# Bidirectional gated delta-rule and windowed attention layer with routed experts

A Trainium2 kernel in Tile, and a series of changes to it. Each change is traced through the code, then its result is given.

The kernel normalises and transposes the input into `h_hi` and `h_lo`, an F32R split that `mm3` multiplies with three matmuls per product. Twelve projections pass through `dn_conv` and `dn_turn`, while `decay` and `chunk_mats` build the per-chunk matrices from `de` and store them in `SA_d`. A blocked triangular inversion produces `T_d`, and a scan over 16 chunks runs the forward and backward directions on the two halves of the partitions. Attention, the output projection, the router and the gathered experts follow. Pools with tagged slots hold the tiles, and the framework derives the waits between engines from the recorded reads and writes of each tile, apart from a few manual dependencies such as those in `load_w`.

## The inputs

The reference program's inputs, by name, type and shape:

~~~text
x: float32 [1, 1024, 1024]
ln1_g: float32 [1, 1024]
w_in: float32 [1, 1024, 3600]
attn_q_norm_g: float32 [1, 64]
attn_k_norm_g: float32 [1, 64]
attn_rpb: float32 [1, 8, 15, 31]
attn_out_norm_g: float32 [1, 512]
dn_conv_w: float32 [1, 5, 1536]
dn_a_log: float32 [1, 2, 4]
dn_dt_bias: float32 [1, 2, 4]
dn_out_norm_g: float32 [1, 128]
w_out: float32 [1, 1024, 1024]
ln2_g: float32 [1, 1024]
router_group_w: float32 [1, 1024, 8]
router_group_b: float32 [1, 8]
router_expert_w: float32 [1, 1024, 64]
router_expert_b: float32 [1, 64]
expert_w_gate: float32 [1, 64, 1024, 256]
expert_w_up: float32 [1, 64, 1024, 256]
expert_w_down: float32 [1, 64, 256, 1024]
~~~

## The kernel

This version passes the check below. Parts that the changes do not touch are left out, as marked.

~~~python
from contextlib import ExitStack
import concourse.bass as bass
import concourse.tile as tile
from concourse import mybir
from concourse.masks import make_identity
from concourse._compat import with_exitstack
F32 = mybir.dt.float32
F32R = mybir.dt.float32r
I32 = mybir.dt.int32
U32 = mybir.dt.uint32
AF = mybir.ActivationFunctionType
OP = mybir.AluOpType
BF16 = mybir.dt.bfloat16
AX = mybir.AxisListType
PSUM = bass.MemoryType.PSUM
DRAM = bass.MemoryType.DRAM
P = 128
S = 1024
D = 1024
NT = S // P
NK = D // P
AH, AD = 8, 64
DH, DD = 4, 128
CH = 64
NCH = S // CH
EPS = 1e-6
NEG = -1.0e30
CAP = 64
OOB = 65536.0
KC0 = (0, 8, 24, 32)
@with_exitstack
def tile_layer(ctx, tc, a, out):
    nc = tc.nc
    pe, act, dve, pool, sp = nc.tensor, nc.scalar, nc.vector, nc.gpsimd, nc.sync
    cst = ctx.enter_context(tc.tile_pool(name="cst", bufs=1))
    dram = ctx.enter_context(tc.tile_pool(name="scr", bufs=1, space=DRAM))
    ident = cst.tile([P, P], F32, name="ident")
    make_identity(nc, ident)
    mhalf = cst.tile([P, 32], F32, name="mhalf")
    pool.memset(mhalf, -0.5)
    def rsqrt(dst, src):
        n = src.shape[1]
        pool.tensor_tensor(dst, src, mhalf[:, :n], op=OP.pow)
    mix = ExitStack()
    psF = mix.enter_context(tc.tile_pool(name="psF", bufs=3, space=PSUM))
    prj = ExitStack()
    hpool = prj.enter_context(tc.tile_pool(name="hpool", bufs=1))
    h_hi = hpool.tile([P, NK, S], F32R, name="h_hi")
    h_lo = hpool.tile([P, NK, S], F32R, name="h_lo")
    lng = ExitStack()
    dnp = lng.enter_context(tc.tile_pool(name="dnp", bufs=1, side="right"))
    qkT = dnp.tile([P, DH, NCH, 2 * CH], F32, name="qkT")
    wpl = prj.enter_context(tc.tile_pool(name="wpl", bufs=2))
    psP = ExitStack()
    psB = psP.enter_context(tc.tile_pool(name="psB", bufs=5, space=PSUM, side="right"))
    def load_split(src, cols):
        hi = wpl.tile([P, NK, 256], F32R, name="w_hi")[:, :, :cols]
        lo = wpl.tile([P, NK, 256], F32R, name="w_lo")[:, :, :cols]
        for k in range(0, NK, 2):
            raw = wpl.tile([P, 2, 256], F32, name="w_raw")[:, :, :cols]
            sp.dma_start(raw, src[:, k:k + 2])
            act.activation(hi[:, k:k + 2], raw, AF.Copy)
            dve.tensor_sub(lo[:, k:k + 2], raw, hi[:, k:k + 2].bitcast(F32))
        return hi, lo
    def mm3(dst, st, mv):
        n = len(st)
        for i in range(n):
            (sh, sl), (mh, ml) = st[i], mv[i]
            pe.matmul(dst, sh, mh, start=(i == 0), stop=False)
            pe.matmul(dst, sh, ml, start=False, stop=False)
            pe.matmul(dst, sl, mh, start=False, stop=(i == n - 1))
    e0 = ExitStack()
    xp = e0.enter_context(tc.tile_pool(name="xp", bufs=8, side="right"))
    xs = e0.enter_context(tc.tile_pool(name="xs", bufs=2, side="right"))
    ln1 = cst.tile([P, NK], F32, name="ln1")
    ss = cst.tile([P, 3, NT], F32, name="ss")
    hn = []
    for t in range(NT):
        xt = xp.tile([P, D], F32, name="xt")
        (sp if t % 2 == 0 else act).dma_start(xt, a["x"][t * P:(t + 1) * P, :])
        if t == 3:
            act.dma_start(ln1, a["ln1"])
        hn.append(xt)
    for t in range(NT):
        xt = hn[t]
        sq = xs.tile([P, D], F32, name="sq")
        if t % 2 == 0:
            act.activation(sq, xt, AF.Square, accum_out=ss[:, 0, t:t + 1])
        else:
            dve.tensor_tensor_reduce(sq, xt, xt, 1.0, 0.0, op0=OP.mult, op1=OP.add, accum_out=ss[:, 0, t:t + 1])
        dve.tensor_scalar(ss[:, 1, t:t + 1], ss[:, 0, t:t + 1], 1.0 / D, EPS, op0=OP.mult, op1=OP.add)
        rsqrt(ss[:, 2, t:t + 1], ss[:, 1, t:t + 1])
        dve.tensor_scalar(xt, xt, ss[:, 2, t:t + 1], None, op0=OP.mult)
        if t % 4 == 3:
            t0 = t - 3
            for k in range(NK):
                pt = psB.tile([P, 4, P], F32, name="pB")
                for j in range(4):
                    pe.transpose(pt[:, j, :], hn[t0 + j][:, k * P:(k + 1) * P], ident)
                hi = h_hi[:, k, t0 * P:(t0 + 4) * P]
                pf = pt.rearrange("p a b -> p (a b)")
                act.activation(hi, pf, AF.Copy, scale=ln1[:, k:k + 1])
                dve.scalar_tensor_tensor(h_lo[:, k, t0 * P:(t0 + 4) * P], pf, ln1[:, k:k + 1], hi.bitcast(F32),
                                         op0=OP.mult, op1=OP.subtract)
    e0.close()
    onesm = cst.tile([P, P], F32, name="onesm")
    pool.memset(onesm, 1.0)
    blk = dnp.tile([P, 2, 64], F32, name="blk")
# ... lines 109 to 111 left out
    sel = dnp.tile([P, 2, P], F32, name="sel")
# ... lines 113 to 115 left out
    tri = dnp.tile([P, 2, 64], F32, name="tri")
# ... lines 117 to 121 left out
    ag = dnp.tile([P, 2, DH], F32, name="ag")
# ... lines 123 to 125 left out
    convw = dnp.tile([P, 12, 5], F32, name="convw")
    act.dma_start(convw, a["convw"])
    qkg = cst.tile([P, 2], F32, name="qkg")
# ... lines 129 to 131 left out
    cv = dnw.enter_context(tc.tile_pool(name="cv", bufs=2))
    nat = dnw.enter_context(tc.tile_pool(name="nat", bufs=2))
    dabT = cv.tile([64, S], F32, name="acc")
    whi, wlo = load_split(a["w_dab"], 64)
    for n in range(2):
        pd = psF.tile([P, 512], F32, name="pA")
        mm3(pd[:64, :], [(whi[:, k, :], wlo[:, k, :]) for k in range(NK)],
            [(h_hi[:, k, n * 512:(n + 1) * 512], h_lo[:, k, n * 512:(n + 1) * 512]) for k in range(NK)])
        act.activation(dabT[:, n * 512:(n + 1) * 512], pd[:64, :], AF.Copy)
    step = lambda d, n: n if d == 0 else NCH - 1 - n
    gt = dnp.tile([P, 10, NCH, DH], F32, name="gt")
    X, T1, T2, BETA, G, GC, EGC, DL, C1, C2 = (gt[:, i] for i in range(10))
    egl = dnp.tile([P, 2, NCH, DH], F32, name="egl")
    nE = dnp.tile([P, NCH, DH], F32, name="nE")
    def gates():
        pg = psB.tile([P, 512], F32, name="pB")
        pgv = pg[:, :128].rearrange("p (n c) -> p n c", c=8)
        for n in range(NCH):
            for d in range(2):
                pe.matmul(pgv[d * 64:(d + 1) * 64, step(d, n), :], dabT[d * 32:d * 32 + 8, n * CH:(n + 1) * CH],
                          ident[d * 32:d * 32 + 8, d * 32:d * 32 + 8], start=True, stop=True)
        bc = lambda v: v[:, None, :].to_broadcast([P, NCH, DH])
        act.activation(T1, pgv[:, :, 4:8], AF.Exp, scale=-1.0)
# ... lines 155 to 174 left out
        pc = psB.tile([P, 512], F32, name="pB")
        pcv = pc[:, :256].rearrange("p (c n h) -> p c n h", c=4, h=DH)
        pe.matmul(pc[:, 0:64], tri.rearrange("p a b -> p (a b)"), Gf, start=True, stop=True)
        pe.matmul(pc[:, 64:128], blk.rearrange("p a b -> p (a b)"), Gf, start=True, stop=True)
        for d in range(2):
            pe.matmul(pc[:, 128 + d * 64:192 + d * 64], sel[:, d, :], Gf, start=True, stop=True)
        act.activation(GC, pcv[:, 0], AF.Copy)
        act.activation(egl, pcv[:, 2:4], AF.Exp)
        dve.tensor_tensor(DL, pcv[:, 1], GC, op=OP.subtract)
# ... lines 184 to 186 left out
    k_d = dram.tile([S, DH, DD], F32, name="k_d")
    v_d = dram.tile([S, DH, DD], F32, name="v_d")
    SA_d = dram.tile([P, NCH, DH, 2, CH], F32, name="SA_d")
    kq = cst.tile([P, 4, NT, DH], F32, name="kq")
    cq = cst.tile([P, 3, NT, DH], F32, name="cq")
    KSS, QSS, NK1, RK = (kq[:, i] for i in range(4))
    def dn_mm(m, wsp):
        whi, wlo = (v[:, :, (m % 2) * P:(m % 2) * P + P] for v in wsp)
        raw = cv.tile([P, S + 4], F32, name="raw")
        pool.memset(raw[:, 0:2], 0.0)
        pool.memset(raw[:, S + 2:S + 4], 0.0)
        for n in range(2):
            pd = psF.tile([P, 512], F32, name="pA")
            mm3(pd, [(whi[:, k, :], wlo[:, k, :]) for k in range(NK)],
                [(h_hi[:, k, n * 512:(n + 1) * 512], h_lo[:, k, n * 512:(n + 1) * 512]) for k in range(NK)])
            act.activation(raw[:, 2 + n * 512:2 + (n + 1) * 512], pd, AF.Copy)
        return raw
    def dn_conv(m, raw):
        sec, h = divmod(m, 4)
        acc = cv.tile([P, S], F32, name="acc")
        act.activation(acc, raw[:, 0:S], AF.Copy, scale=convw[:, m, 0:1])
        for t in range(1, 5):
            dve.scalar_tensor_tensor(acc, raw[:, t:t + S], convw[:, m, t:t + 1], acc, op0=OP.mult, op1=OP.add)
        act.activation(acc, acc, AF.Silu)
        if sec < 2:
            pool.tensor_copy(qkT[:, h, :, sec * CH:(sec + 1) * CH], acc.rearrange("p (n c) -> p n c", c=CH))
        return acc
    def dn_turn(m, dst):
        sec, h = divmod(m, 4)
        for t in range(0, NT, 4):
            pt = psB.tile([P, 4, P], F32, name="pB")
            for j in range(4):
                pe.transpose(pt[:, j, :], dst[:, (t + j) * P:(t + j + 1) * P], ident)
            if sec < 2:
                sq = nat.tile([P, 4, P], F32, name="sq")
                act.activation(sq, pt, AF.Square)
                dve.tensor_reduce((KSS, QSS)[sec][:, t:t + 4, h], sq, axis=AX.X, op=OP.add)
            if sec != 1:
                nt = nat.tile([P, 4, P], F32, name="nt")
                if sec == 0:
                    act.activation(nt, pt, AF.Copy)
                else:
                    dve.tensor_tensor(nt, pt, NK1[:, t:t + 4, h, None].to_broadcast([P, 4, P]), op=OP.mult)
                pool.dma_start((k_d, v_d)[sec // 2].rearrange("(t p) h e -> p t h e", p=P)[:, t:t + 4, h], nt)
    dec = ExitStack()
    dcp = dec.enter_context(tc.tile_pool(name="dcp", bufs=1, side="right"))
    dc2 = dec.enter_context(tc.tile_pool(name="dc2", bufs=2, side="right"))
    de = dcp.tile([P, NCH, DH, CH], F32, name="de")
    gc_d = dram.tile([NCH * DH, P], F32, name="gc_d")
    def gc_rows():
        pt = psB.tile([P, 512], F32, name="pB")
        pe.transpose(pt[:64, :P], GC.rearrange("p n h -> p (n h)"), ident)
        gT = dcp.tile([64, P], F32, name="gT")
        act.activation(gT, pt[:64, :P], AF.Copy)
        pool.dma_start(gc_d, gT)
        for n in range(0, NCH, 8):
            for d in range(2):
                src = gc_d[n * DH:(n + 8) * DH, d * 64:(d + 1) * 64][None].to_broadcast([64, 8 * DH, CH])
                pool.dma_start(de[d * 64:(d + 1) * 64, n:n + 8].rearrange("p n h c -> p (n h) c"), src)
    def decay(n):
        gcb = GC[:, n:n + 2, :].rearrange("p n h -> p (n h)")[:, :, None].to_broadcast([P, 8, CH])
        dn = de[:, n:n + 2].rearrange("p n h c -> p (n h) c")
        dve.tensor_tensor(dn, dn, gcb, op=OP.subtract)
        pool.affine_select(dn[0:64], dn[0:64], pattern=[[0, 8], [1, CH]], compare_op=OP.is_ge, fill=NEG,
                           base=0, channel_multiplier=-1)
        pool.affine_select(dn[64:128], dn[64:128], pattern=[[0, 8], [-1, CH]], compare_op=OP.is_ge, fill=NEG,
                           base=0, channel_multiplier=1)
        act.activation(dn, dn, AF.Exp)
    def norm_head(m):
        sec, h = divmod(m, 4)
        if sec == 0:
            dve.tensor_scalar(KSS[:, :, h], KSS[:, :, h], EPS, None, op0=OP.add)
            rsqrt(RK[:, :, h], KSS[:, :, h])
            dve.tensor_tensor(NK1[:, :, h], KSS[:, :, h], RK[:, :, h], op=OP.mult)
        elif sec == 1:
            dve.tensor_scalar(cq[:, 0, :, h], QSS[:, :, h], EPS, float(DD), op0=OP.add, op1=OP.mult)
            rsqrt(cq[:, 1, :, h], cq[:, 0, :, h])
            dve.reciprocal(cq[:, 2, :, h], cq[:, 0, :, h])
    def norms():
        prk = psB.tile([P, 512], F32, name="pB")
        rkv = prk[:, :64].rearrange("p (n h) -> p n h", h=DH)
        rkr = dc2.tile([P, NT, DH], F32, name="rkr")
        for t in range(NT):
            pool.tensor_copy(rkr[:, NT - 1 - t], RK[:, t])
        rk2 = rkv.rearrange("p (t b) h -> p t b h", b=2)
        for b in range(2):
            idb = ident[:, b * 64:b * 64 + 64]
            pe.matmul(rk2[0:64, :, b], idb, RK, start=True, stop=True)
            pe.matmul(rk2[64:128, :, 1 - b], idb, rkr, start=True, stop=True)
        dve.tensor_tensor(C2, BETA, rkv, op=OP.mult)
        dve.tensor_tensor(C1, C2, rkv, op=OP.mult)
        dve.tensor_tensor(DL, DL, C1, op=OP.mult)
    def chunk_mats(n):
        dve.tensor_tensor(de[:, n:n + 2], de[:, n:n + 2], C1[:, n:n + 2, :, None].to_broadcast([P, 2, DH, CH]), op=OP.mult)
        cm = dc2.tile([P, 2, DH, 2, CH], F32, name="cm")
        for j in range(2):
            pG = psB.tile([P, DH, 2, CH], F32, name="pB")
            for hh in range(DH):
                for d in range(2):
                    kq_c = qkT[:, hh, step(d, n + j)]
                    pe.matmul(pG[d * 64:(d + 1) * 64, hh], kq_c[:, 0:CH], kq_c, start=True, stop=True)
            dve.tensor_tensor(cm[:, j], pG, de[:, n + j, :, None, :].to_broadcast([P, DH, 2, CH]), op=OP.mult)
        pool.dma_start(SA_d[:, n:n + 2], cm)
    last = None
    for m in range(12):
        if m % 2 == 0:
            wsp = load_split(a["w_dn"][m // 2], 256)
        raw = dn_mm(m, wsp)
        if m == 0:
            gates()
            gc_rows()
        if last is not None:
            dn_turn(m - 1, last)
            norm_head(m - 1)
        last = dn_conv(m, raw)
        if 1 <= m < 9:
            decay(2 * (m - 1))
# ... lines 304 to 311 left out
    npool = prj.enter_context(tc.tile_pool(name="npool", bufs=2, reuse_waits="tile"))
    z_d = dram.tile([S, DH * DD], F32, name="z_d")
    av_d = dram.tile([S, AH * AD], F32, name="av_d")
    q_d = dram.tile([2, P, 2, 2, 2, S // 2], F32, name="q_d")
    kk_d = dram.tile([2, P, 2, 2, S], F32, name="kk_d")
    border = (2, 3, 0, 1, 6, 4, 7, 5)
    def nat_mm(tp, wsp):
        pd = psF.tile([P, 2, 256], F32, name="pA")
        for j in range(2):
            tk = slice((2 * tp + j) * P, (2 * tp + j + 1) * P)
            mm3(pd[:, j], [(h_hi[:, k, tk], h_lo[:, k, tk]) for k in range(NK)],
                [(wsp[0][:, k, :], wsp[1][:, k, :]) for k in range(NK)])
        return pd
    def nat_out(b, tp, pd):
        kind, half = divmod(b, 2)
        ev = npool.tile([P, 2, 256], F32, name="ev")
        act.activation(ev, pd, AF.Copy)
        dst = (z_d, av_d)[kind][tp * 256:(tp + 1) * 256, half * 256:(half + 1) * 256]
        act.dma_start(dst.rearrange("(j p) c -> p j c", p=P), ev)
    def nat_norm(pd):
        pv = pd.rearrange("p j (h e) -> p (j h) e", e=AD)
        qn = npool.tile([P, 8, AD], F32, name="qn")
        rs = npool.tile([P, 3, 8], F32, name="rsn")
        act.activation(qn, pv, AF.Square)
        dve.tensor_reduce(rs[:, 0], qn, axis=AX.X, op=OP.add)
        dve.tensor_scalar(rs[:, 1], rs[:, 0], 1.0 / AD, EPS, op0=OP.mult, op1=OP.add)
        rsqrt(rs[:, 2], rs[:, 1])
        dve.tensor_tensor(qn, pv, rs[:, 2, :, None].to_broadcast([P, 8, AD]), op=OP.mult)
        return qn
    def nat_turn(b, tp, qn):
        kind, half = divmod(b, 2)
        pt = psF.tile([P, 2, 2, P], F32, name="pA")
        for j in range(2):
            for c in range(2):
                dst = pt[:, c, j]
                if kind == 2:
                    dst = pt[:, c].rearrange("p j t -> p (j t)").rearrange("p (w r x) -> p r w x", w=4, r=4)[:, 2 * j:2 * j + 2]
                pe.transpose(dst, qn[:, j * 4 + c * 2:j * 4 + c * 2 + 2].rearrange("p h e -> p (h e)"), ident)
        gain = qkg[:, kind - 2:kind - 1]
        pf = pt.rearrange("p c j t -> p c (j t)")
        ev = npool.tile([P, 2, 2, 256], F32, name="ev2")
        act.activation(ev[:, 0].bitcast(F32R), pf, AF.Copy, scale=gain)
        dve.scalar_tensor_tensor(ev[:, 1], pf, gain, ev[:, 0], op0=OP.mult, op1=OP.subtract)
        if kind == 3:
            pool.dma_start(kk_d[half].rearrange("p i c t -> p (i c) t")[:, :, tp * 256:(tp + 1) * 256],
                           ev.rearrange("p i c t -> p (i c) t"))
        else:
            dst = q_d[half, :, tp // 2].rearrange("p i c (w y) -> p (i c w) y", w=4)
            pool.dma_start(dst[:, :, tp % 2 * 64:tp % 2 * 64 + 64], ev.rearrange("p i c (w y) -> p (i c w) y", w=4))
    ws = {b: load_split(a["w_nat"][b], 256) for b in border[:2]}
    scn = ExitStack()
    X_d = dram.tile([2, P, 2, 32, 32], F32, name="X_d")
    T_d = dram.tile([P, NCH, DH, CH], F32, name="T_d")
    NH = NCH * DH
    Sv = SA_d.rearrange("(d b r) n h s (e c) -> s d b e (n h) r c", d=2, b=2, e=2)[0]
    inv = ExitStack()
    cbp = inv.enter_context(tc.tile_pool(name="cbp", bufs=1, side="right"))
    cb = cbp.tile([P, NH, 32], F32, name="cb")
    pool.dma_start(cb[0:32], Sv[0, 0, 1].rearrange("m r c -> r m c"))
    pool.dma_start(cb[96:128], Sv[1, 1, 0].rearrange("m r c -> r m c"))
    with tc.tile_pool(name="sy", bufs=1, side="right") as sy:
        sa = sy.tile([P, 2, 32, 32], F32, name="sa")
        sf = sy.tile([P, 2, 32, 32], F32, name="sf")
        xt = sy.tile([P, 2, 32, 32], F32, name="xt")
        tmp = sy.tile([P, 512], F32, name="tmp")
        for b in range(2):
            pool.dma_start(sf[0:64, b], Sv[0, b, b])
            pool.dma_start(sa[64:128, b], Sv[1, b, b])
        act.activation(sa[0:64], sf[0:64].rearrange("p b j i -> p b i j"), AF.Copy)
        pool.memset(xt, 0.0)
        pool.memset(xt.rearrange("p b c r -> p b (c r)")[:, :, 0:1024:33], 1.0)
        for j in range(31):
            shape = [P, 2, j + 1, 31 - j]
            tv = tmp[:, :2 * (j + 1) * (31 - j)].rearrange("p (b c i) -> p b c i", b=2, c=j + 1)
            dve.tensor_tensor(tv, sa[:, :, None, j + 1:32, j].to_broadcast(shape),
                              xt[:, :, 0:j + 1, j:j + 1].to_broadcast(shape), op=OP.mult)
            xv = xt[:, :, 0:j + 1, j + 1:32]
            dve.tensor_tensor(xv, xv, tv, op=OP.subtract)
        act.activation(sf, xt.rearrange("p b c r -> p b r c"), AF.Copy)
        pool.dma_start(X_d[0], xt)
        act.dma_start(X_d[1], sf)
    with tc.tile_pool(name="ty", bufs=1, side="right") as ty:
        TT = ty.tile([P, NH, CH], F32, name="TT")
        XdT = ty.tile([P, NH, 32], F32, name="XdT")
        wt = ty.tile([P, NH, 32], F32, name="wt")
        pool.memset(TT[32:64, :, 0:32], 0.0)
        pool.memset(TT[64:96, :, 32:64], 0.0)
        for m0, m1 in ((0, 16), (16, 64)):
            for d in range(2):
                for b in range(2):
                    p0 = d * 64 + b * 32
                    pool.dma_start(TT[p0:p0 + 32, m0:m1, b * 32:b * 32 + 32],
                                   X_d[d, d * 64 + m0:d * 64 + m1, b].rearrange("m p q -> p m q"))
                    sp.dma_start(XdT[p0:p0 + 32, m0:m1], X_d[1 - d, d * 64 + m0:d * 64 + m1, b].rearrange("m p q -> p m q"))
        for g in range(4):
            ms = range(g * 16, g * 16 + 16)
            gs = slice(g * 16, g * 16 + 16)
            pw = psB.tile([P, 16, 32], F32, name="pB")
            for m in ms:
                pe.matmul(pw[32:64, m % 16], cb[0:32, m], XdT[0:32, m], start=True, stop=True)
                pe.matmul(pw[64:96, m % 16], cb[96:128, m], XdT[96:128, m], start=True, stop=True)
            act.activation(wt[32:64, gs], pw[32:64], AF.Copy)
            dve.tensor_copy(wt[64:96, gs], pw[64:96])
            px = psB.tile([P, 16, 32], F32, name="pB")
            for m in ms:
                pe.matmul(px[0:32, m % 16], wt[32:64, m], TT[32:64, m, 32:64], start=True, stop=True)
                pe.matmul(px[96:128, m % 16], wt[64:96, m], TT[64:96, m, 0:32], start=True, stop=True)
            act.activation(TT[0:32, gs, 32:64], px[0:32], AF.Copy, scale=-1.0)
            dve.tensor_scalar(TT[96:128, gs, 0:32], px[96:128], -1.0, None, op0=OP.mult)
            pool.dma_start(T_d[:, g * 4:g * 4 + 4], TT[:, gs].rearrange("p (n h) c -> p n h c", h=DH))
    inv.close()
    psP.close()
    on_d = dram.tile([2, S, DH * DD], F32, name="on_d")
    sc1 = scn.enter_context(tc.tile_pool(name="sc1", bufs=1, side="right"))
    sc2 = scn.enter_context(tc.tile_pool(name="sc2", bufs=2, side="right"))
    psK = scn.enter_context(tc.tile_pool(name="psK", bufs=1, space=PSUM, side="right"))
    hf = [slice(d * 64, d * 64 + 64) for d in range(2)]
    atb = [sc1.tile([P, 2, DH, 2, CH], F32, name=f"at{i}") for i in range(2)]
    wb = [sc1.tile([P, DH, 2, DD], F32, name=f"w{i}") for i in range(2)]
# ... lines 431 to 434 left out
    for n in range(NCH):
        ch = [slice(step(d, n) * CH, step(d, n) * CH + CH) for d in range(2)]
        kn = sc2.tile([P, DH, DD], F32, name="kn")
        vn = sc2.tile([P, DH, DD], F32, name="vn")
        at, w = atb[n % 2], wb[n % 2]
        for d in range(2):
            sp.dma_start(at[hf[d], 1, :, d], T_d[hf[d], n])
            sp.dma_start(vn[hf[d]], v_d[ch[d]])
        for d in range(2):
            sp.dma_start(kn[hf[d]], k_d[ch[d]])
            sp.dma_start(at[hf[d], 0, :, d], SA_d[hf[d], n, :, 1])
        kd = sc2.tile([P, DH, DD], F32, name="kd")
        pool.tensor_tensor(kd, kn, DL[:, n, :, None].to_broadcast([P, DH, DD]), op=OP.mult)
        if n == 0:
            r = vn
        else:
            r = sc2.tile([P, DH, DD], F32, name="r")
            pk = [psK.tile([P, DH, DD], F32, name=f"pk{d}") for d in range(2)]
            for h in range(DH):
                for d in range(2):
                    pe.matmul(pk[d][:, h], qkT[:, h, step(d, n)], st[:, h, d], start=True, stop=True)
                for d in range(2):
                    dve.scalar_tensor_tensor(r[hf[d], h], pk[d][hf[0], h], nE[hf[d], n, h:h + 1], vn[hf[d], h],
                                             op0=OP.mult, op1=OP.add)
        pw = psK.tile([P, DH, DD], F32, name="pw")
        for h in range(DH):
            pe.matmul(pw[:, h], at[:, 1, h], r[:, h], start=True, stop=True)
            if h % 2 == 1:
                act.activation(w[hf[0], h - 1:h + 1, 0], pw[hf[0], h - 1:h + 1], AF.Copy)
                dve.tensor_copy(w[hf[1], h - 1:h + 1, 1], pw[hf[1], h - 1:h + 1])
        wc = sc2.tile([P, DH, DD], F32, name="wc")
        act.activation(wc, pw, AF.Copy)
        if n < NCH - 1:
            sn = sc2.tile([P, DH, 2, DD], F32, name="sn")
            for g in range(0, DH, 2):
                ps = psK.tile([P, 2, 2, DD], F32, name=f"ps{g}")
                for h in range(g, g + 2):
                    pe.matmul(ps[:, h - g], kd[:, h], w[:, h], start=True, stop=True)
                if n == 0:
                    dve.tensor_copy(sn[:, g:g + 2], ps)
# ... lines 475 to 479 left out
        o = sc2.tile([P, DH, DD], F32, name="o")
        if n > 0:
            for h in range(DH):
                for d in range(2):
                    act.activation(o[hf[d], h], pk[d][hf[1], h], AF.Copy, scale=EGC[hf[d], n, h:h + 1])
        po = psK.tile([P, DH, DD], F32, name="pw")
        for h in range(DH):
            pe.matmul(po[:, h], at[:, 0, h].rearrange("p d c -> p (d c)"), wc[:, h], start=True, stop=True)
        if n == 0:
            dve.tensor_copy(o, po)
# ... lines 490 to 515 left out
    a1 = e4.enter_context(tc.tile_pool(name="a1", bufs=1, side="right", reuse_waits="tile"))
    a2 = e4.enter_context(tc.tile_pool(name="a2", bufs=2, side="right", reuse_waits="tile"))
    psQ = mix.enter_context(tc.tile_pool(name="psQ", bufs=2, space=PSUM, side="right", reuse_waits="tile"))
    aTs = [a1.tile([P, AH // 2, S // 2], F32, name="aT")]
    vw = a1.tile([P, 4, 4, AH * AD], F32, name="vw")
# ... lines 521 to 524 left out
    kls = [a1.tile([P, 2, 768], F32R, name=f"kl{i}") for i in range(2)]
# ... lines 526 to 529 left out
    def load_qk(half, pr):
        q2 = a2.tile([P, 2, 512], F32R, name="q2")
        k2 = a2.tile([P, 2, 768], F32R, name="k2")
        kl = kls[pr % 2]
        heads = lambda v: v.rearrange("(h e) t -> e h t", h=2)
        ks = slice(half * 256, half * 256 + 768)
        for u in range(2):
            pool.dma_start(q2[u * 64:(u + 1) * 64], heads(q_d[pr // 2, :, half, u, pr % 2]))
            pool.dma_start(k2[u * 64:(u + 1) * 64], heads(kk_d[pr // 2, :, 0, pr % 2, ks]))
        pool.dma_start(kl[0:64], heads(kk_d[pr // 2, :, 1, pr % 2, ks]))
        qks[half, pr] = q2, k2, kl
    def attn_logits(i):
# ... lines 542 to 547 left out
        if h == 0 and w != 2:
            bts[half, pr, w] = a2.tile([P, 2, 384], F32, name="bt")
# ... lines 550 to 552 left out
        pq = psQ.tile([P, 384], F32, name="pq")
# ... lines 554 to 556 left out
        mx = a2.tile([P, 4], F32, name="mx", bufs=4)
        lg = lgs[i] = a2.tile([P, 384], F32, name="lg", bufs=3)
# ... lines 559 to 563 left out
    def attn_turn(i):
        lg, h = lgs.pop(i), blocks[i][3]
        pt = psQ.tile([P, 4, P], F32, name="pt")
        for g in range(3):
            pe.transpose(pt[:, g], lg[:, g * P:(g + 1) * P], ident)
        if h == 0:
            pTs[i // 2] = a2.tile([P, 3, 2, P], F32, name="pT")
        act.activation(pTs[i // 2][:, :, h], pt[:, 0:3], AF.Copy)
    def attn_values(i):
        half, pr, w, h = blocks[i]
        if h == 0:
            return None
        pv, pT = psQ.tile([P, 2, P], F32, name="pv", bufs=1), pTs.pop(i // 2)
        for g in range(3):
            pe.matmul(pv, vw[:, w, half + g, pr * P:(pr + 1) * P], pT[:, g], start=(g == 0), stop=(g == 2))
        av = aTs[half][:, pr].rearrange("p (r c) -> p r c", c=64)[:, :, w * 16:w * 16 + 16]
        for h in range(2):
            hs = slice(h * 64, h * 64 + 64)
            ins = dve.tensor_copy(av[hs], pv[hs, h].rearrange("p (r c) -> p r c", c=16))
        return ins
    def attn_step(i):
        if i < len(blocks):
            attn_logits(i)
        if 0 <= i - 2 < len(blocks):
            attn_turn(i - 2)
        if 0 <= i - 3 < len(blocks):
            return attn_values(i - 3)
# ... lines 591 to 601 left out
    rc = mix.enter_context(tc.tile_pool(name="rc", bufs=1, reuse_waits="tile"))
    o2 = mix.enter_context(tc.tile_pool(name="o2", bufs=2, reuse_waits="tile"))
    opj = ExitStack()
    atp = opj.enter_context(tc.tile_pool(name="atp", bufs=1, reuse_waits="tile"))
    aTs.append(atp.tile([P, AH // 2, S // 2], F32, name="aT"))
    wop = opj.enter_context(tc.tile_pool(name="wop", bufs=1, reuse_waits="tile"))
    dng = rc.tile([P, 1], F32, name="dng")
    sp.dma_start(dng, a["dng"])
    aog = rc.tile([P, AH // 2], F32, name="aog")
    sp.dma_start(aog, a["aog"])
    def load_wo(half):
        hi = wop.tile([P, 4, D], F32R, name="wo_hi")
        lo = wop.tile([P, 4, D], F32R, name="wo_lo")
        for k in range(4):
            for n in range(0, D, 512):
                raw = wop.tile([P, 512], F32, name="wo_raw", bufs=2)
                sp.dma_start(raw, a["w_out"][:, half * 4 + k, n:n + 512])
                act.activation(hi[:, k, n:n + 512], raw, AF.Copy)
                dve.tensor_sub(lo[:, k, n:n + 512], raw, hi[:, k, n:n + 512].bitcast(F32))
        return hi, lo
    xd_d = dram.tile([S, D], F32, name="xd_d")
    dns = {}
    def dn_pre(t):
        tk = slice(t * P, (t + 1) * P)
        zt = o2.tile([P, DH, DD], F32, name="zt")
        sp.dma_start(zt.rearrange("p h e -> p (h e)"), z_d[tk])
        ot = o2.tile([P, DH, DD], F32, name="ot")
        ob = o2.tile([P, DH, DD], F32, name="ob")
        sp.dma_start(ot.rearrange("p h e -> p (h e)"), on_d[0, tk])
        sp.dma_start(ob.rearrange("p h e -> p (h e)"), on_d[1, tk])
        x2 = o2.tile([P, D], F32, name="x2", bufs=5)
# ... lines 633 to 636 left out
        ms = o2.tile([P, 3, DH], F32, name="ms")
# ... lines 638 to 645 left out
    def dn_turn2(t):
        ot, x2 = dns[t]
        pt = psF.tile([P, DH, P], F32, name="pA")
        for h in range(DH):
            pe.transpose(pt[:, h], ot[:, h], ident)
        d_hi = o2.tile([P, DH, P], F32R, name="t_hi")
        d_lo = o2.tile([P, DH, P], F32R, name="t_lo")
        act.activation(d_hi, pt, AF.Copy, scale=dng)
        dve.scalar_tensor_tensor(d_lo, pt, dng, d_hi.bitcast(F32), op0=OP.mult, op1=OP.subtract)
        dns[t] = d_hi, d_lo, x2
    def dn_mm2(t):
        d_hi, d_lo, x2 = dns.pop(t)
        for n in range(2):
            pw = psF.tile([P, 512], F32, name="pA")
            cs = slice(n * 512, (n + 1) * 512)
            mm3(pw, [(d_hi[:, k], d_lo[:, k]) for k in range(4)], [(wo[0][:, k, cs], wo[1][:, k, cs]) for k in range(4)])
            dve.tensor_tensor(x2[:, cs], pw, x2[:, cs], op=OP.add)
        pool.dma_start(xd_d[t * P:(t + 1) * P], x2)
    tbl = dram.tile([64 * S, 4], I32, name="tbl")
    tblv = tbl.rearrange("(b p r) w -> b p r w", p=P, r=32)
    ln2 = rc.tile([P, 2, NK], F32, name="ln2")
    wr = rc.tile([P, NK, 72], F32, name="wr")
    br = rc.tile([P, 72], F32, name="br")
    iot = rc.tile([P, P], F32, name="iot")
    tokm = rc.tile([P, NT], F32, name="tokm")
    tab = rc.tile([P, 64, 3], F32, name="tab")
    tokc = rc.tile([P, NT], F32, name="tokc")
    before = rc.tile([P, P], BF16, name="before")
    onesb = rc.tile([P, P], BF16, name="onesb")
    oh = rc.tile([P, NT, 64], BF16, name="oh")
    x2_d = dram.tile([S, D], F32, name="x2_d")
    fa = rc.tile([P, 2, NT], F32, name="fa")
    fq = rc.tile([P, NT, P], F32, name="fq")
    def router_consts():
        pad = rc.tile([P, 32, 4], I32, name="pad")
# ... lines 681 to 694 left out
    def ao_pre(t):
        aT = aTs[t // 4][:, :, t % 4 * P:t % 4 * P + P]
        x2 = o2.tile([P, D], F32, name="x2", bufs=5)
        sp.dma_start(x2, xd_d[t * P:(t + 1) * P])
        sq = o2.tile([P, AH // 2, P], F32, name="zt")
        act.activation(sq, aT, AF.Square)
        a_hi = o2.tile([P, AH // 2, P], F32R, name="t_hi")
        a_lo = o2.tile([P, AH // 2, P], F32R, name="t_lo")
# ... lines 703 to 707 left out
    def ao_mm(t):
        x2, a_hi, a_lo = aos[t]
        tk = slice(t * P, (t + 1) * P)
        psa = psQ.tile([P, 384], F32, name="pq")
# ... lines 712 to 714 left out
        for n in range(2):
            pw = psF.tile([P, 512], F32, name="pA")
# ... lines 717 to 723 left out
    def router_turn(t):
        x2 = aos.pop(t)[0]
        rt = o2.tile([P, 64], F32, name="rt")
        xT = o2.tile([P, NK, P], F32, name="xTr")
# ... lines 728 to 730 left out
        for g in range(2):
            pt = psQ.tile([P, 4, P], F32, name="pt")
# ... lines 733 to 739 left out
    def router_pick(t):
        rt, xT = rts[t]
        pl = psQ.tile([P, 384], F32, name="pq")
        for k in range(NK):
            pe.matmul(pl[:, :72], xT[:, k], wr[:, k], start=(k == 0), stop=(k == NK - 1))
        lg = o2.tile([P, 72], F32, name="rlg")
        with tc.issue_after(x2s[min(t + 2, NT - 1)].ins):
            dve.scalar_tensor_tensor(lg, pl[:, :72], rt[:, 2:3], br, op0=OP.mult, op1=OP.add)
        mi = o2.tile([P, 2, 8], U32, name="mi")
        mf = o2.tile([P, 2, 8], F32, name="mf")
# ... lines 750 to 756 left out
        ig = o2.tile([P, 8, 8], F32, name="ig")
# ... lines 758 to 762 left out
        gk = o2.tile([P, 2, 2], F32, name="gk")
        EID, RNK = (gk[:, i] for i in range(2))
        vt = o2.tile([P, 2, 3], F32, name="vt")
        GATE = vt[:, :, 1]
        dve.scalar_tensor_tensor(EID, gs.to_broadcast([P, 2]), 8.0, mf[:, 1, 0:2], op0=OP.mult, op1=OP.add)
        o64 = o2.tile([P, 2, 64], F32, name="o64")
# ... lines 769 to 775 left out
        row = o2.tile([P, 2, 4], I32, name="row", bufs=NT)
# ... lines 777 to 782 left out
        vals = o2.tile([P, 2, 64, 3], F32, name="vals", bufs=1)
# ... lines 784 to 787 left out
    def router_rank(t):
        o64, EID, RNK, row, vals = rts.pop(t)
        pn = psQ.tile([P, P], F32, name="pv", bufs=1)
# ... lines 791 to 795 left out
        ro = o2.tile([P, 2, P], F32, name="ro", bufs=1)
        pl = psQ.tile([P, 384], F32, name="pq")
# ... lines 798 to 806 left out
        slot = o2.tile([P, 2], I32, name="slot", bufs=NT)
# ... lines 808 to 836 left out
    mwA = ctx.enter_context(tc.tile_pool(name="mwA", bufs=4, side="right", reuse_waits="tile"))
    def load_w(mw, e, eng=sp, after=None, how=mybir.DependencyClass.Sync, parts=(0, 1)):
        ws = []
        for i in parts:
            w = mw.tile([P, 2048], F32, name="wd") if i else mw.tile([P, 2, 2048], F32, name="wg")
            ins = eng.dma_start(w, a[("w_gu", "w_down")[i]][e])
            if after is not None:
                tc.add_manual_dep(ins.ins, after.ins.name, mybir.DependencyInfo(how, mybir.DependencyReason.DATA),
                                  reason="more urgent transfers first")
            ws.append(w)
        return ws
# ... lines 848 to 850 left out
    for f, t in [(None, 0)] + tail:
# ... lines 852 to 855 left out
        if f is ao_mm and t == NT - 1:
            opj.close()
            mwB = ctx.enter_context(tc.tile_pool(name="mwB", bufs=1, side="right", reuse_waits="tile"))
            m1 = ctx.enter_context(tc.tile_pool(name="m1", bufs=1, side="right", reuse_waits="tile"))
            wt.setdefault(steps[2][1], [[], []])[0] += load_w(mwB, steps[2][1], after=ins)
            tS = [m1.tile([P, 32, 4], I32, name=f"tS{i}") for i in range(2)]
            ln2p = m1.tile([P, NK], F32, name="ln2p")
            act.dma_start(ln2p, a["ln2"][:, 1])
            LA = 3
            xgb = [m1.tile([P, D], F32, name=f"xg{i}") for i in range(LA + 1)]
# ... lines 866 to 873 left out
    cnt = rc.tile([1, 64], F32, name="cnt")
    lim = rc.tile([1, 14], F32, name="lim")
    over = o2.tile([P, D], F32, name="x2", bufs=5)[0:1, :64 * 14].rearrange("p (e i) -> p e i", i=14)
    ci = cst.tile([1, 128], I32, name="ci")
    pn = psQ.tile([P, P], F32, name="pv", bufs=1)
# ... lines 879 to 889 left out
    m2 = ctx.enter_context(tc.tile_pool(name="m2", bufs=2, reuse_waits="tile"))
    mwG = ctx.enter_context(tc.tile_pool(name="mwG", bufs=2, reuse_waits="tile"))
    mwD = ctx.enter_context(tc.tile_pool(name="mwD", bufs=1, reuse_waits="tile"))
    psX = ctx.enter_context(tc.tile_pool(name="psX", bufs=2, space=PSUM, reuse_waits="tile"))
    rows = {gp: [] for gp in range(4)}
    def gather(xg, meta, n):
        return pool.indirect_dma_start(out=xg[:n], out_offset=None, in_=x2_d, in_offset=bass.IndirectOffsetOnAxis(ap=meta[:n, 0:1], axis=0),
                                bounds_check=S - 1, oob_is_err=False)
    def turn(xg, n):
        xT = m2.tile([P, NK, P], F32, name="xT", bufs=3)
        for g in range(2):
            pt = psX.tile([P, 4, P], F32, name="pt")
            for k in range(4):
                pe.transpose(pt[:, k, :n], xg[:n, g * 4 + k:D:NK], ident[:n, :n])
            dve.tensor_tensor(xT[:, g * 4:g * 4 + 4, :n], pt[:, :, :n],
                              ln2p[:, g * 4:g * 4 + 4, None].to_broadcast([P, 4, n]), op=OP.mult)
        return xT
    def experts(ws, meta, xT, gp, between=None):
        n = CAP * len(ws)
        mf = meta.bitcast(F32)
        pp = psX.tile([P, 2, 256], F32, name="pp")
# ... lines 911 to 918 left out
        sg = m2.tile([P, 256], F32, name="sg")
        act.activation(sg[:n], pp[:n, 0], AF.Silu, scale=mf[:n, 3:4])
        dve.scalar_tensor_tensor(sg[:n], pp[:n, 1], mf[:n, 3:4], sg[:n], op0=OP.mult, op1=OP.mult)
        ph = psX.tile([P, 2, P], F32, name="ph", bufs=1)
        for k in range(2):
            pe.transpose(ph[:, k, :n], sg[:n, k:256:2], ident[:n, :n])
        hT = m2.tile([P, 2, P], F32, name="hT")
        act.activation(hT[:, :, :n], ph[:, :, :n], AF.Copy)
        yg = m2.tile([P, D], F32, name="yg", bufs=3)
        for c in range(2):
            cs = slice(c * 512, (c + 1) * 512)
            po = psX.tile([P, 512], F32, name="po")
# ... lines 931 to 944 left out
    NS = len(steps)
# ... lines 946 to 950 left out
    def second(i):
        e = steps[i][1]
        more[i] = nc.values_load(ci[:, e:e + 1], min_val=0, max_val=S)
        with tc.If(more[i] > CAP):
            gather(xgb[i % (LA + 1)], tS[1][:, e], P)
    for i in range(LA):
        ins = gather(xgb[i], tS[0][:, steps[i][1]], P)
    for i in placed[-2:]:
        tc.add_manual_dep(i.ins, ins.ins.name, mybir.DependencyInfo(mybir.DependencyClass.NoSync, mybir.DependencyReason.DATA),
# ... lines 960 to 971 left out
        def ahead():
            if i + 1 < NS:
                xTs[i + 1] = turn(xgb[(i + 1) % (LA + 1)], P)
# ... lines 975 to 980 left out
    with tc.If(rest > 0):
        with tc.For_i(0, 64) as e:
            left = nc.values_load(ci[:, bass.ds(e + 64, 1)], min_val=0, max_val=14)
            with tc.For_i(0, left) as i:
                w = load_w(mwA, e)
                meta = m2.tile([P, 4], I32, name="meta")
# ... lines 987 to 989 left out
def layout(inputs):
# ... lines 991 to 1010 left out
    a["qkg"] = np.stack([np.tile(g[k][0], 2) for k in ("attn_q_norm_g", "attn_k_norm_g")], 1)
# ... lines 1012 to 1036 left out
def kernel(**inputs):
    import concourse.bacc as bacc
    from concourse.bass_utils import run_bass_kernel_spmd
    arrays = layout(inputs)
    nc = bacc.Bacc("TRN2", target_bir_lowering=False, num_devices=1)
    args = {k: nc.dram_tensor(f"in_{k}", v.shape, mybir.dt.from_np(v.dtype), kind="ExternalInput").ap()
            for k, v in arrays.items()}
    out = nc.dram_tensor("out", (S, D), F32, kind="ExternalOutput").ap()
    with tile.TileContext(nc) as tc:
        tile_layer(tc, args, out)
    r = run_bass_kernel_spmd(nc, [{f"in_{k}": v for k, v in arrays.items()}], core_ids=[0])
    return r.results[0]["out"].reshape(1, S, D)
~~~

## The check

Each version is built for the chip and then run in the instruction-level simulator with its race detector on. The run must end, and the outputs must be finite and agree with the reference within bounds. A version can fail by a data race (a PSUM bank conflict among them), a semaphore race, a deadlock, NaN or inf, wrong values, a read of memory that it has not written, or a refusal by the build. The simulator fills memory that was never written with NaN and refuses most reads of bytes that still belong to an earlier tile. Tile gives a tile its slot at its first write; tiles of one tag take their slots in the order in which the code first writes them, while other ready work may be reordered; a deadlock over slots is found when the kernel is built.

## Change 1, to the kernel above

~~~diff
--- before.py
+++ after.py
@@ -132,12 +132,19 @@
     cv = dnw.enter_context(tc.tile_pool(name="cv", bufs=2))
     nat = dnw.enter_context(tc.tile_pool(name="nat", bufs=2))
     dabT = cv.tile([64, S], F32, name="acc")
-    whi, wlo = load_split(a["w_dab"], 64)
+    wab = wpl.tile([P, NK, 256], F32R, name="w_hi")[:, :, :P]
+    rab = cv.tile([P, NK, 64], F32, name="raw")
+    sp.dma_start(rab, a["w_dab"])
+    act.activation(wab[:, :, 0:64], rab, AF.Copy)
+    dve.tensor_sub(wab[:, :, 64:128], rab, wab[:, :, 0:64].bitcast(F32))
     for n in range(2):
+        ns = slice(n * 512, (n + 1) * 512)
         pd = psF.tile([P, 512], F32, name="pA")
-        mm3(pd[:64, :], [(whi[:, k, :], wlo[:, k, :]) for k in range(NK)],
-            [(h_hi[:, k, n * 512:(n + 1) * 512], h_lo[:, k, n * 512:(n + 1) * 512]) for k in range(NK)])
-        act.activation(dabT[:, n * 512:(n + 1) * 512], pd[:64, :], AF.Copy)
+        for k in range(NK):
+            pe.matmul(pd, wab[:, k], h_hi[:, k, ns], start=(k == 0), stop=False)
+            pe.matmul(pd, wab[:, k], h_lo[:, k, ns], start=False, stop=(k == NK - 1))
+        act.activation(dabT[:, ns], pd[0:64], AF.Copy)
+        dve.tensor_tensor(dabT[:, ns], dabT[:, ns], pd[64:128], op=OP.add)
     step = lambda d, n: n if d == 0 else NCH - 1 - n
     gt = dnp.tile([P, 10, NCH, DH], F32, name="gt")
     X, T1, T2, BETA, G, GC, EGC, DL, C1, C2 = (gt[:, i] for i in range(10))
~~~

The projection of `w_dab` now loads its weights through `rab`, stacks the rounded part and the remainder side by side in `wab`, and adds the two halves of `pd` into `dabT`. Two things are to be checked: whether `pd[0:64]` and `pd[64:128]` sum to the full product on the right partitions of `dabT`, and whether `wab` and `rab` fit the slot order of tags `w_hi` and `raw`.

The stationary operand `wab[:, k]` has 128 columns, and `wab[:, :, 0:64]` and `wab[:, :, 64:128]` fill all of them. Column i becomes output partition i. Each `pd` takes 16 matmuls, with start set only on the first, so `pd[0:64]` holds the rounded weights times `h_hi` plus `h_lo`, and `pd[64:128]` holds the remainder times the same. `act` copies the first half into partitions 0 to 63 of `dabT`, then `dve` adds the second half there, ordered by `dabT`. That add has one PSUM input, within the limit that the Trainium skill's page "PSUM — Partial Sum Buffer" gives for a VectorE instruction. The sum is the full product.

`wab` is the first `w_hi` tile, and the next split takes the second slot. `rab` needs 8 x 64 x 4 = 2048 bytes, and the largest `raw` tile needs 4112. Its two readers wait only for its DMA and for `wab`, so `dn_mm(1)` receives that slot after both reads. No reader waits for a later tile of either tag, so no circle forms.

Verdict: it passes the check.

Result: the version passed the check.

## Change 2, on top of change 1

~~~diff
--- before.py
+++ after.py
@@ -258,6 +258,8 @@
                            base=0, channel_multiplier=-1)
         pool.affine_select(dn[64:128], dn[64:128], pattern=[[0, 8], [-1, CH]], compare_op=OP.is_ge, fill=NEG,
                            base=0, channel_multiplier=1)
+    def decay_exp(n):
+        dn = de[:, n:n + 2].rearrange("p n h c -> p (n h) c")
         act.activation(dn, dn, AF.Exp)
     def norm_head(m):
         sec, h = divmod(m, 4)
@@ -306,8 +308,12 @@
             dn_turn(m - 1, last)
             norm_head(m - 1)
         last = dn_conv(m, raw)
-        if 1 <= m < 9:
-            decay(2 * (m - 1))
+        if 1 <= m <= 4:
+            decay(4 * m - 4)
+            decay(4 * m - 2)
+        if m in (4, 6):
+            for n in range((m - 4) * 4, (m - 2) * 4, 2):
+                decay_exp(n)
         if m == 5:
             norms()
         if m >= 8:
~~~

The exponential leaves `decay` for a new `decay_exp`, `decay` runs twice per step for `m` from 1 to 4, and `decay_exp` runs in groups at `m` equal to 4 and 6. Two things are to be checked: whether every chunk pair of `de` is masked once before its `decay_exp`, and whether every pair passes `decay_exp` once before `chunk_mats` reads it.

For `m` from 1 to 4, `decay(4 * m - 4)` and `decay(4 * m - 2)` receive n = 0 and 2, 4 and 6, 8 and 10, 12 and 14. These are the eight pairs of the 16 chunks, each named once, so `GC` is subtracted once and both `affine_select` calls run once per pair. `GC` and all of `de` are written at `m == 0` by `gates()` and `gc_rows()`, before the first call.

At `m` equal to 4 the range is 0 to 8 in steps of 2, and at 6 it is 8 to 16. That gives `decay_exp` for 0, 2, 4, 6 and then 8, 10, 12, 14, again eight pairs once each. Pairs 12 and 14 are masked at step 4, two steps before their exponential.

`chunk_mats` reads both halves of `qkT` for all four heads, and `dn_conv(7, raw)` writes the last of them, so it follows step 7. The recorded accesses to `de` order `act` before `dve`, and every masked entry is exp(-1e30), which is 0.

Verdict: it passes the check.

Result: the version passed the check.

## Change 3, on top of change 2

~~~diff
--- before.py
+++ after.py
@@ -74,7 +74,7 @@
     xs = e0.enter_context(tc.tile_pool(name="xs", bufs=2, side="right"))
     ln1 = cst.tile([P, NK], F32, name="ln1")
     ss = cst.tile([P, 3, NT], F32, name="ss")
-    hn = []
+    hn, dgs = [], []
     for t in range(NT):
         xt = xp.tile([P, D], F32, name="xt")
         (sp if t % 2 == 0 else act).dma_start(xt, a["x"][t * P:(t + 1) * P, :])
@@ -84,19 +84,21 @@
     for t in range(NT):
         xt = hn[t]
         sq = xs.tile([P, D], F32, name="sq")
-        if t % 2 == 0:
+        if t % 4 != 1:
             act.activation(sq, xt, AF.Square, accum_out=ss[:, 0, t:t + 1])
         else:
             dve.tensor_tensor_reduce(sq, xt, xt, 1.0, 0.0, op0=OP.mult, op1=OP.add, accum_out=ss[:, 0, t:t + 1])
         dve.tensor_scalar(ss[:, 1, t:t + 1], ss[:, 0, t:t + 1], 1.0 / D, EPS, op0=OP.mult, op1=OP.add)
         rsqrt(ss[:, 2, t:t + 1], ss[:, 1, t:t + 1])
-        dve.tensor_scalar(xt, xt, ss[:, 2, t:t + 1], None, op0=OP.mult)
+        dg = xs.tile([P, P], F32, name="dg", bufs=NT)
+        dve.tensor_scalar(dg, ident, ss[:, 2, t:t + 1], None, op0=OP.mult)
+        dgs.append(dg)
         if t % 4 == 3:
             t0 = t - 3
             for k in range(NK):
                 pt = psB.tile([P, 4, P], F32, name="pB")
                 for j in range(4):
-                    pe.transpose(pt[:, j, :], hn[t0 + j][:, k * P:(k + 1) * P], ident)
+                    pe.matmul(pt[:, j, :], hn[t0 + j][:, k * P:(k + 1) * P], dgs[t0 + j], start=True, stop=True)
                 hi = h_hi[:, k, t0 * P:(t0 + 4) * P]
                 pf = pt.rearrange("p a b -> p (a b)")
                 act.activation(hi, pf, AF.Copy, scale=ln1[:, k:k + 1])
~~~

The row scaling of `xt` is replaced by a diagonal tile `dg` that a matmul applies while transposing, and more squares move to `act`. Two things are to be checked: whether the matmul of unscaled `hn[t0 + j]` with `dgs[t0 + j]` yields the scaled transpose accurately enough for `h_hi` and `h_lo`, and whether every `dg` keeps its slot in `xs` until its last matmul.

`dg` is `ident` times a per-partition value from `ss[:, 2, t:t + 1]`, so it is diagonal. The matmul contracts over the 128 tokens: output (f, t') sums `hn` at (t, f) times `dg` at (t, t'). Of 128 products, 127 have an exact zero factor, and one is x times its row scale. Both operands are F32, so F32R rounding still begins only at `hi` and `h_lo`, and `act` and `dve` read the same `pf`. Four matmuls share the 2048-byte bank of `pt`, each with start set. The Trainium skill's page "PSUM — Partial Sum Buffer" states that such a start clears written bits over the bank but keeps data; the four use disjoint columns and none accumulates, so all four results stand.

`dg` has its own tag with `bufs=NT`, eight slots of 512 bytes for eight tiles. No `dg` replaces another, and `e0` closes after the matmuls of `t0` = 0 and 4 have been recorded as accessors. `sq` keeps two slots, and only its `accum_out` in `ss` is used afterwards.

Verdict: it passes the check.

Result: the version passed the check.

## Change 4, to the kernel above

~~~diff
--- before.py
+++ after.py
@@ -74,7 +74,7 @@
     xs = e0.enter_context(tc.tile_pool(name="xs", bufs=2, side="right"))
     ln1 = cst.tile([P, NK], F32, name="ln1")
     ss = cst.tile([P, 3, NT], F32, name="ss")
-    hn = []
+    hn, dgs = [], []
     for t in range(NT):
         xt = xp.tile([P, D], F32, name="xt")
         (sp if t % 2 == 0 else act).dma_start(xt, a["x"][t * P:(t + 1) * P, :])
@@ -84,19 +84,21 @@
     for t in range(NT):
         xt = hn[t]
         sq = xs.tile([P, D], F32, name="sq")
-        if t % 2 == 0:
+        if t % 4 != 1:
             act.activation(sq, xt, AF.Square, accum_out=ss[:, 0, t:t + 1])
         else:
             dve.tensor_tensor_reduce(sq, xt, xt, 1.0, 0.0, op0=OP.mult, op1=OP.add, accum_out=ss[:, 0, t:t + 1])
         dve.tensor_scalar(ss[:, 1, t:t + 1], ss[:, 0, t:t + 1], 1.0 / D, EPS, op0=OP.mult, op1=OP.add)
         rsqrt(ss[:, 2, t:t + 1], ss[:, 1, t:t + 1])
-        dve.tensor_scalar(xt, xt, ss[:, 2, t:t + 1], None, op0=OP.mult)
+        dg = xs.tile([P, P], F32, name="dg", bufs=NT)
+        dve.tensor_scalar(dg, ident, ss[:, 2, t:t + 1], None, op0=OP.mult)
+        dgs.append(dg)
         if t % 4 == 3:
             t0 = t - 3
             for k in range(NK):
                 pt = psB.tile([P, 4, P], F32, name="pB")
                 for j in range(4):
-                    pe.transpose(pt[:, j, :], hn[t0 + j][:, k * P:(k + 1) * P], ident)
+                    pe.matmul(pt[:, j, :], hn[t0 + j][:, k * P:(k + 1) * P], dgs[t0 + j], start=True, stop=True)
                 hi = h_hi[:, k, t0 * P:(t0 + 4) * P]
                 pf = pt.rearrange("p a b -> p (a b)")
                 act.activation(hi, pf, AF.Copy, scale=ln1[:, k:k + 1])
@@ -251,6 +253,8 @@
                            base=0, channel_multiplier=-1)
         pool.affine_select(dn[64:128], dn[64:128], pattern=[[0, 8], [-1, CH]], compare_op=OP.is_ge, fill=NEG,
                            base=0, channel_multiplier=1)
+    def decay_exp(n):
+        dn = de[:, n:n + 2].rearrange("p n h c -> p (n h) c")
         act.activation(dn, dn, AF.Exp)
     def norm_head(m):
         sec, h = divmod(m, 4)
@@ -299,8 +303,12 @@
             dn_turn(m - 1, last)
             norm_head(m - 1)
         last = dn_conv(m, raw)
-        if 1 <= m < 9:
-            decay(2 * (m - 1))
+        if 1 <= m <= 4:
+            decay(4 * m - 4)
+            decay(4 * m - 2)
+        if m in (4, 6):
+            for n in range((m - 4) * 4, (m - 2) * 4, 2):
+                decay_exp(n)
         if m == 5:
             norms()
         if m >= 8:
~~~

Row scaling moves from `xt` into a matmul with diagonal `dg`, more squares go to `act`, and the exponential of `decay` moves to `decay_exp` with a new call schedule. Two things are to be checked: whether each pair of `de` is masked, then exponentiated once, before `chunk_mats` reads it, and whether the matmul with `dgs[t0 + j]` gives the scaled transpose while that tile holds its slot.

`gates()` and `gc_rows()` fill `GC` and all of `de` at `m == 0`. Steps 1 to 4 call `decay` with 0, 2, then 4, 6, then 8, 10, then 12, 14: eight pairs, one mask each. Step 4 then calls `decay_exp` for 0, 2, 4 and 6, and step 6 for 8, 10, 12 and 14. Each pair is exponentiated once, after its mask. `chunk_mats` is called only from `m` equal to 8 on, so its read of `de` is recorded after both groups, and the recorded accesses to `de` order `act` before `dve`.

`dg` carries the row scale on its diagonal and zeros elsewhere. With `hn[t0 + j]` as the stationary operand, output (f, t) is x at (t, f) times the scale of row t, plus 127 zero products. All operands are F32. `pt` is one bank, and its four matmuls write separate 128-column ranges without accumulating, so each start leaves the others' data intact.

The tag `dg` has `bufs=NT`, eight slots for eight tiles, so no later `dg` displaces one that a matmul still reads.

Verdict: it passes the check.

Result: the version passed the check.

## Change 5, on top of change 1

~~~diff
--- before.py
+++ after.py
@@ -258,6 +258,8 @@
                            base=0, channel_multiplier=-1)
         pool.affine_select(dn[64:128], dn[64:128], pattern=[[0, 8], [-1, CH]], compare_op=OP.is_ge, fill=NEG,
                            base=0, channel_multiplier=1)
+    def decay_exp(n):
+        dn = de[:, n:n + 2].rearrange("p n h c -> p (n h) c")
         act.activation(dn, dn, AF.Exp)
     def norm_head(m):
         sec, h = divmod(m, 4)
~~~

The `AF.Exp` activation that ended `decay` is placed in a new function `decay_exp(n)`, which rebuilds the view `dn` of `de`. Two things are to be checked: whether the view `dn` in `decay_exp` covers the same chunk pair that `decay` masks, and whether every pair of `de` passes through `AF.Exp` once between its masking and its read in `chunk_mats`.

Both functions build `dn` as `de[:, n:n + 2].rearrange("p n h c -> p (n h) c")`, eight rows of 64 columns for chunks n and n + 1. The two views agree.

The loop calls `decay(2 * (m - 1))` for `m` from 1 to 8, so all eight pairs are subtracted and masked. The line `act.activation(dn, dn, AF.Exp)` now belongs to `decay_exp`, a name that this diff creates and does not call. The version it starts from has no such name to call, so the exponential runs zero times.

`chunk_mats` therefore scales raw `GC` differences, and `NEG` in 2016 of every 4096 entries, into `SA_d`. Side 0 feeds 31 elimination steps, which compound log differences that no exponential bounds, so `wc` grows. Side 1 reaches `at[hf[d], 0, :, d]` with entries of -1e30 times `C1` and a `pG` value where zeros belong. `po`, the scan tile named "pw", sums those entries times `wc`. fp32 ends at 3.4e38, so 3.4e8 from `C1`, `pG`, `wc` and the sum is the whole margin, and `po` overflows.

Verdict: it produces NaN or inf.

Result: the version produced NaN or inf.

~~~text
NonfiniteError: pw_2286 has 40186 nonfinite elements, 61.3189697265625%
~~~

## Change 6, on top of change 2

~~~diff
--- before.py
+++ after.py
@@ -74,7 +74,7 @@
     xs = e0.enter_context(tc.tile_pool(name="xs", bufs=2, side="right"))
     ln1 = cst.tile([P, NK], F32, name="ln1")
     ss = cst.tile([P, 3, NT], F32, name="ss")
-    hn = []
+    hn, dgs = [], []
     for t in range(NT):
         xt = xp.tile([P, D], F32, name="xt")
         (sp if t % 2 == 0 else act).dma_start(xt, a["x"][t * P:(t + 1) * P, :])
@@ -90,13 +90,15 @@
             dve.tensor_tensor_reduce(sq, xt, xt, 1.0, 0.0, op0=OP.mult, op1=OP.add, accum_out=ss[:, 0, t:t + 1])
         dve.tensor_scalar(ss[:, 1, t:t + 1], ss[:, 0, t:t + 1], 1.0 / D, EPS, op0=OP.mult, op1=OP.add)
         rsqrt(ss[:, 2, t:t + 1], ss[:, 1, t:t + 1])
-        dve.tensor_scalar(xt, xt, ss[:, 2, t:t + 1], None, op0=OP.mult)
+        dg = xs.tile([P, P], F32, name="dg", bufs=NT)
+        dve.tensor_scalar(dg, ident, ss[:, 2, t:t + 1], None, op0=OP.mult)
+        dgs.append(dg)
         if t % 4 == 3:
             t0 = t - 3
             for k in range(NK):
                 pt = psB.tile([P, 4, P], F32, name="pB")
                 for j in range(4):
-                    pe.transpose(pt[:, j, :], hn[t0 + j][:, k * P:(k + 1) * P], ident)
+                    pe.matmul(pt[:, j, :], hn[t0 + j][:, k * P:(k + 1) * P], dgs[t0 + j], start=True, stop=True)
                 hi = h_hi[:, k, t0 * P:(t0 + 4) * P]
                 pf = pt.rearrange("p a b -> p (a b)")
                 act.activation(hi, pf, AF.Copy, scale=ln1[:, k:k + 1])
~~~

The in-place scaling of `xt` is replaced by a diagonal tile `dg`, built from `ident` and the row's `ss` value, and the transposes become matmuls against it. Two things are to be checked: whether all eight `dg` tiles of `xs` have slots that stay valid until their matmuls have read them, and whether each matmul into `pt` equals the transpose of the scaled rows within the bounds.

`dg = xs.tile([P, P], F32, name="dg", bufs=NT)` gives its tag eight slots, and the loop creates eight tiles, one per `t`. At 512 bytes each they take 4 KiB per partition. The matmuls of `t0` = 0 read tiles 0 to 3 at `t == 3`, and those of `t0` = 4 read tiles 4 to 7 at `t == 7`. No ninth tile exists to claim a slot, and `e0.close()` follows the last matmul, whose access the release depends on.

`dve.tensor_scalar(dg, ident, ss[:, 2, t:t + 1], None, op0=OP.mult)` waits for the `pool` write of that `ss` column and leaves `ident` unchanged. The result is zero off the diagonal. Contracting `hn[t0 + j]` with it over tokens leaves, at output (f, t), the single product of x at (t, f) and the scale of row t. `xt` is no longer written after its load, so the matmul sees unscaled rows and applies the scale once. Operands are F32 and accumulation is FP32, so `hi` and `h_lo` split the same values up to fp32 rounding.

Verdict: it passes the check.

Result: the version passed the check.
